# A change to a kernel

A Trainium2 kernel in raw Bass. Each change is traced through the code before it is run; then its result is given, and at the end why.

## The inputs

From the reference program:

~~~python
D_MODEL = 1024
BATCH = 1
SEQ = 256
DEPTH = 2
F32 = jnp.float32
N_EVEN = (DEPTH + 1) // 2
N_ODD = DEPTH // 2
EPS = 1e-6
ROPE_THETA = 500000.0
HG_DIM = 128
HG_WIDTH = D_MODEL // 2
HG_HEADS = HG_WIDTH // HG_DIM
HG_CHUNK = 64
NSA_HD = 64
NSA_WIDTH = D_MODEL // 2
NSA_HEADS = NSA_WIDTH // NSA_HD
NSA_KV = 2
CMP_LEN = 32
CMP_STRIDE = 16
CMP_HIDDEN = 256
SEL_LEN = 64
SEL_TOPN = 8
NSA_WINDOW = 512
NSA_QBLOCK = 64
FORCE_BONUS = 1e4
SWA_HD = 64
SWA_HEADS = D_MODEL // SWA_HD
SWA_KV = 2
SWA_WINDOW = 128
SWA_QBLOCK = 128
N_GROUPS = 4
EXP_PER_GROUP = 8
N_EXPERTS = N_GROUPS * EXP_PER_GROUP
TOP_K = 2
EXPERT_FF = 512
MOE_BLOCK = 256
EV_PROJ = 4 * HG_WIDTH + NSA_WIDTH + 6 * NSA_KV * NSA_HD + 3 * NSA_HEADS
OD_PROJ = SWA_HEADS * SWA_HD + 2 * SWA_KV * SWA_HD
kernel_name = 'hybrid_hgrn2_nsa_swa_hmoe'
~~~

The reference program's inputs, by name, type and shape:

~~~text
x: float32 [1, 256, 1024]
ev_norm: float32 [1, 1024]
ev_w_in: float32 [1, 1024, 3352]
hg_lb_logits: float32 [2, 512]
hg_out_gain: float32 [1, 128]
nsa_q_gain: float32 [1, 64]
nsa_k_gain: float32 [1, 3, 64]
nsa_cmp_pe: float32 [1, 2, 32, 64]
nsa_cmp_w1: float32 [1, 2, 2048, 256]
nsa_cmp_w2: float32 [1, 2, 256, 64]
ev_w_out: float32 [1, 1024, 1024]
od_norm: float32 [1, 1024]
od_w_in: float32 [1, 1024, 1280]
swa_q_gain: float32 [1, 64]
swa_k_gain: float32 [1, 64]
swa_sinks: float32 [1, 16]
od_w_out: float32 [1, 1024, 1024]
moe_norm: float32 [2, 1024]
moe_w_grp: float32 [2, 1024, 4]
moe_b_grp: float32 [2, 4]
moe_w_exp: float32 [2, 1024, 32]
moe_b_exp: float32 [2, 32]
moe_w_gate: float32 [2, 32, 1024, 512]
moe_w_up: float32 [2, 32, 1024, 512]
moe_w_down: float32 [2, 32, 512, 1024]
~~~

## The kernel

This version passes the check below. Parts that the changes do not touch are left out, as marked.

~~~python
from contextlib import ExitStack
import numpy as np
import concourse.bass as bass
from concourse import mybir
P = 128
S = 256
TT = S // P
D = 1024
KD = D // P
EPS = 1e-6
HG_H, HG_D = 4, 128
HGW = HG_H * HG_D
HD = 64
NH, NG = 8, 2
CMP_LEN, CMP_STRIDE, CMP_HID = 32, 16, 256
NCMP = S // CMP_STRIDE - CMP_LEN // CMP_STRIDE + 1
SW_H, SW_G = 16, 2
N_EXP, N_GRP, FF = 32, 4, 512
NR = N_GRP + N_EXP
CAP = 32
QE = 4
QUADS = N_EXP // QE
MAXP = S // CAP
CW = 4096
NRING, NSIDE = 7, 4
NSLOT = NRING + NSIDE
EV_CHUNKS, OD_CHUNKS = 11, 5
QC = 3 * QE
# ... lines 29 to 31 left out
N_CHUNKS = MOE1 + QC * QUADS
DONE_ODD = EV_CHUNKS
DONE_MOE = (EV_CHUNKS, EV_CHUNKS + OD_CHUNKS)
TWICE = 7
MOE_SLOT = ((4, 5, 6, 0, 1, TWICE, 8, 2, 3, 9, 10, TWICE), (2, 3, 4, 5, 6, TWICE, 8, 0, 1, 9, 10, TWICE))
ODD_SLOT = (4, 5, 6, 0, 1)
EARLY = 4
THETA = 500000.0
NEG = -1.0e30
LN_EXP, SILU = "natural_log_exp_and_others", "silu_and_others"
LEVELS = 9
THR = CAP
def even_slot(c):
    return c % NRING
def loads_before(slot, layer):
    even = len([c for c in range(EV_CHUNKS) if even_slot(c) == slot])
    return even + (1 if layer == 1 and slot in ODD_SLOT else 0)
def columns(parts):
    at, out = 0, {}
    for name, n in parts:
        out[name] = (at, at + n)
        at += n
    return out, at
SMALL, SMALL_N = columns([
# ... lines 56 to 59 left out
SMALL_FIRST = SMALL["lb"][1]
TABLE, TABLE_N = columns([
# ... lines 62 to 64 left out
def build(nc, weights, small, table, x_in, out):
    F, I32 = mybir.dt.float32, mybir.dt.int32
    ALU, ACT, AX = mybir.AluOpType, mybir.ActivationFunctionType, mybir.AxisListType
    ctx = ExitStack()
    with ctx:
        def sb(name, shape, dt=F):
            return ctx.enter_context(nc.sbuf_tensor(name, shape, dt))
        def sem(name):
            return ctx.enter_context(nc.semaphore(name))
        ring = sb("ring", [P, NRING, CW])
        SM = sb("SM", [P, SMALL_N])
        TB = sb("TB", [P, TABLE_N])
        x = sb("x", [P, TT, D])
        xn = sb("xn", [P, TT, D])
        probT = sb("probT", [P, 2, 1024])
# ... lines 80 to 90 left out
        def piece(shape, names, **sizes):
            nonlocal at
            n = int(np.prod(shape))
            at += n
            return side[3][:, at - n:at].rearrange("p (%s) -> p %s" % (names, names), **sizes)
# ... lines 96 to 102 left out
        scr = sb("scr", [P, TT * 12 * HD])
# ... lines 104 to 109 left out
        PS = ctx.enter_context(nc.psum_tensor("PS", [P, 8, 512], F))
# ... lines 111 to 130 left out
        flat = heads[:, :, :, :].rearrange("p a h d -> p (a h d)")
        kcd = flat[0:16, 768:1024].rearrange("p (g r d) -> p g r d", g=2, r=2)
        pc = flat[:, 1024:1280].rearrange("p (a h n) -> p a h n", a=TT, h=NH)
        rt = flat[:, 1280:1280 + 5 * TT * N_EXP].rearrange("p (r a e) -> p r a e", r=5, a=TT)
        lg = flat[:, 1280 + 5 * TT * N_EXP:1280 + 5 * TT * N_EXP + TT * NR].rearrange("p (a n) -> p a n", a=TT)
        gatherT = probT[:, 0, :].rearrange("p (k c) -> p k c", k=KD)
        yq = probT[:, 1, :]
        scr6 = scr[:, :].rearrange("p (b a c) -> p b a c", b=6, a=2)
        silu, hid, hidT = scr6[:, 0, :, :], scr6[:, 1, :, :], scr6[:, 2, :, :]
        pick, pickw = scr6[:, 3, :, :], scr6[:, 4, :, :]
        pickT = scr[:, 5 * S:6 * S]
        def buffer(n):
            return ring[:, n, :] if n < NRING else side[n - NRING][:, :]
        def sm(name, parts=P):
            return SM[0:parts, SMALL[name][0]:SMALL[name][1]]
        def tb(name, parts=P):
            return TB[0:parts, TABLE[name][0]:TABLE[name][1]]
        ident = tb("id")
        ST, _ = columns([("ssq", 2), ("var", 2), ("rs", 2), ("nt", 8), ("eps", 1), ("lbm", 4), ("lbe", 8),
# ... lines 150 to 154 left out
        def s(name, parts=P):
            return st[0:parts, ST[name][0]:ST[name][1]]
# ... lines 157 to 159 left out
        chunk_done = sem("chunk_done")
# ... lines 161 to 190 left out
        routed, grp_shift, grp_exp, e2_shift, e2_exp = (sem("routed"), sem("grp_shift"), sem("grp_exp"),
                                                        sem("e2_shift"), sem("e2_exp"))
        chosen, ranked, route_ready = sem("chosen"), sem("ranked"), sem("route_ready")
        m_pick, m_pickw_turned, m_pickT = sem("m_pick"), sem("m_pickw_turned"), sem("m_pickT")
        m_gathered, m_gatherT = sem("m_gathered"), sem("m_gatherT")
        m_silu, m_hid, m_hid_turned, m_hidT = sem("m_silu"), sem("m_hid"), sem("m_hid_turned"), sem("m_hidT")
        m_y, m_comb, m_acc = sem("m_y"), sem("m_comb"), [sem(f"m_acc{t}") for t in range(TT)]
        m_onehot, m_lowered = sem("m_onehot"), sem("m_lowered")
        stored = sem("stored")
        even_units = [(0, b, t, h0, n) for t, h0, n in ((0, 0, 8), (1, 0, 4), (1, 4, 4)) for b in range(2)]
        odd_units = [(1, 0, t, h0, n) for t, h0, n in
                     ((0, 0, 8), (0, 8, 8), (1, 0, 4), (1, 4, 4), (1, 8, 4), (1, 12, 4))]
        units = even_units + odd_units
# ... lines 204 to 211 left out
        def key_slot(u, h):
            layer, b = units[u][0:2]
            return 2 * b + h // 4 if layer == 0 else h // 8
        def width(u):
            return P if units[u][2] == 0 else S
        def scores_at(u, j):
            w = width(u)
            return PS[:, j * w // 512, j * w % 512:j * w % 512 + w]
        def out_bank(u, j):
            return 4 + j // 4 if units[u][2] == 0 else 4 + u % 2
        block = ctx.enter_context(nc.Block())
        @block.sync
        def _(sp):
            for t in range(TT):
                sp.dma_start(x[:, t, :], x_in[t * P:(t + 1) * P, :]).then_inc(x_loaded[t], 16)
            def load(slot, source):
                return sp.dma_start(buffer(slot), source).then_inc(w_landed[slot], 16)
            def quads(base, first, layer):
                done, slots = DONE_MOE[layer], MOE_SLOT[layer]
                at = 0 if first is None else first
                def row(j, i):
                    return weights[bass.ds(base + j + QC * (i % QUADS), 1)].rearrange("a p n -> p (a n)")
                def again(j, i):
                    sp.wait_ge(chunk_done, done - QC + QC * i + (QC if j == 5 else j + 1))
                    load(slots[j], row(j, i))
                def last_of(i):
                    sp.wait_ge(chunk_done, done + 6 - QC + QC * i)
                    load(TWICE, row(QC - 1, i + QUADS - 1))
                sp.wait_ge(route_ready, layer + 1)
                end = sp.value_load(loop_end[0:1, layer:layer + 1], min_val=QUADS * (layer + 1),
                                    max_val=QUADS * MAXP * (layer + 1))
                for j in range(EARLY):
                    again(j, at + 1)
                last_of(at + 1)
                for j in range(EARLY, QC - 1):
                    again(j, at + 1)
                with sp.Fori(at + 2, end) as i:
                    last_of(i)
                    for j in range(QC - 1):
                        again(j, i)
                last_of(end)
                return end
            for c in range(EV_CHUNKS):
                if c >= NRING:
                    sp.wait_ge(chunk_done, c - NRING + 1)
                load(even_slot(c), weights[c])
            free0 = [(chunk_done, 5), (chunk_done, 6), (chunk_done, 7), (chunk_done, 8), (chunk_done, 9),
                     (cat_ready, 1), (scored, U1), (chunk_done, 10), (chunk_done, 11), (routed, 1), (m_pick, 1)]
            for j, (free, count) in enumerate(free0):
                sp.wait_ge(free, count)
                if free is routed:
                    sp.wait_ge(ssq_ready, 2 * TT)
                load(MOE_SLOT[0][j], weights[MOE0 + j])
            end0 = quads(MOE0, None, 0)
            for k in range(OD_CHUNKS):
                sp.wait_ge(chunk_done, DONE_ODD - QC + QC * end0 + k + 1)
                load(ODD_SLOT[k], weights[ODD0 + k])
            odd = DONE_ODD + QC * end0
            free1 = [(chunk_done, odd - 4), (chunk_done, odd - 3), (chunk_done, odd + 1), (chunk_done, odd + 2),
                     (chunk_done, odd + 3), (chunk_done, odd), (scored, len(units)), (chunk_done, odd + 4),
                     (chunk_done, odd + 5), (routed, 2), (m_pick, end0 + 2)]
            for j, (free, count) in enumerate(free1):
                sp.wait_ge(free, count)
                if free is routed:
                    sp.wait_ge(ssq_ready, 4 * TT)
                load(MOE_SLOT[1][j], weights[MOE1 + j])
            end1 = quads(MOE1, end0, 1)
            for t in range(TT):
                sp.wait_ge(m_acc[t], end1 * 2)
                sp.dma_start(out[t * P:(t + 1) * P, :], x[:, t, :]).then_inc(stored, 16)
            sp.wait_ge(stored, 16 * TT)
        @block.gpsimd
        def _(pool):
            pool.memset(s("eps"), EPS).then_inc(zeroed, 1)
            pool.wait_ge(zeroed, 1)
            pool.memset(scT[:, :, :, :], 0.0).then_inc(zeroed, 1)
            pool.wait_ge(zeroed, 2)
            pool.memset(lrest, 0.0).then_inc(zeroed, 1)
            pool.wait_ge(zeroed, 3)
            pool.memset(kT_lo[64:P, :, :], 0.0).then_inc(zeroed, 1)
            pool.wait_ge(zeroed, 4)
            pool.memset(kT_hi[0:64, :, :], 0.0).then_inc(zeroed, 1)
            pool.wait_ge(zeroed, 5)
            pool.memset(v1[:, :, :, HD:HD + 1], 1.0).then_inc(zeroed, 1)
            pool.wait_ge(zeroed, 6)
            pool.memset(hck[:, :, :, :], 0.0).then_inc(zeroed, 1)
            pool.wait_ge(zeroed, 7)
            pool.memset(hcv[:, :, :, :, :], 0.0).then_inc(zeroed, 1)
            pool.wait_ge(zeroed, 8)
            pool.memset(kcT[:, :, :, :], 0.0).then_inc(zeroed, 1)
            pool.wait_ge(zeroed, 9)
            pool.memset(pc32[:, :, :, :], 0.0).then_inc(zeroed, 1)
            pool.wait_ge(zeroed, 10)
            pool.memset(blocks[:, :, :, :, :], 0.0).then_inc(zeroed, 1)
            n = 0
            for lv in range(1, LEVELS - 1):
                m = 1 << (lv - 1)
                a = lsum.rearrange("p h (n b m) -> p (h n) b m", b=2, m=m)
                r = lrest.rearrange("p h (n b m) -> p (h n) b m", b=2, m=m)
                nb = HG_H * S // (2 * m)
                pool.wait_ge(decay_ready, lv)
                pool.tensor_tensor(r[:, :, 0, :], r[:, :, 0, :], a[:, :, 1, m - 1:m].broadcast_to([P, nb, m]),
                                   ALU.add).then_inc(pool_step, 1)
                n += 1
                pool.wait_ge(pool_step, n)
                pool.tensor_tensor(a[:, :, 1, :], a[:, :, 1, :], a[:, :, 0, m - 1:m].broadcast_to([P, nb, m]),
                                   ALU.add).then_inc(sums_ready, 1)
                pool.wait_ge(sums_ready, lv)
            for t in range(TT):
                pool.wait_ge(hgate_ready, t + 1)
                pool.tensor_tensor(hgate[:, t, :].rearrange("p (h d) -> p h d", h=HG_H),
                                   hgate[:, t, :].rearrange("p (h d) -> p h d", h=HG_H),
                                   sm("hgg").unsqueeze(1).broadcast_to([P, HG_H, HG_D]),
                                   ALU.mult).then_inc(hgate_gained, 1)
            pool.wait_ge(hT_turned, 2 * TT * 2 + 1)
            pool.memset(kT_lo[64:P, :, :], 0.0).then_inc(zeroed, 1)
            pool.wait_ge(zeroed, 12)
            pool.memset(kT_hi[0:64, :, :], 0.0).then_inc(zeroed, 1)
            pool.wait_ge(zeroed, 13)
            pool.memset(v1[:, :, :, HD:HD + 1], 1.0).then_inc(zeroed, 1)
        @block.tensor
        def _(pe):
            def landed(c):
                pe.wait_ge(w_landed[even_slot(c)], 16 * (c // NRING + 1))
                return buffer(even_slot(c))
            def odd_landed(k, iters):
                slot = ODD_SLOT[k]
                pe.wait_ge(w_landed[slot], 16 * (loads_before(slot, 0) + 1) + 16 * iters)
                return buffer(slot)
            def moe_landed(layer, i, j):
                slot = MOE_SLOT[layer][j]
                if slot == TWICE:
                    pe.wait_ge(w_landed[slot], 32 * i + (16 if j == 5 else 32))
                else:
                    pe.wait_ge(w_landed[slot], 16 * (loads_before(slot, layer) + 1) + 16 * i)
                return buffer(slot)
            def turn_tokens(u, t, half, iters=None):
                if u == 0:
                    if t == 0:
                        pe.wait_ge(ident_loaded, 16)
                    pe.wait_ge(xn_ready, t + 1)
                elif u == 2:
                    pe.wait_ge(m_acc[t], iters * 2)
                else:
                    pe.wait_ge(x_ready, 2 * TT * (u // 2) + 2 * t + half + 1)
                source = x if u else xn
                for k in range(4 * half, 4 * half + 4):
                    tr = pe.transpose(PS[:, 2 * t + half, (k % 4) * P:(k % 4 + 1) * P],
                                      source[:, t, k * P:(k + 1) * P], ident)
                tr.then_inc(hT_turned, 1)
            def hT_complete(u, t, half):
                pe.wait_ge(hT_halves[half], TT * u + t + 1)
            def project(w, bank, t, n, ks=range(KD)):
                for k in ks:
                    mm = pe.matmul(PS[:, bank, 0:n], hT[:, k, t * P:(t + 1) * P], w[:, k, 0:n],
                                   start=(k == 0), stop=(k == KD - 1))
                return mm
            def project_T(w, bank0):
                for h in range(HG_H):
                    for k in range(KD):
                        mm = pe.matmul(PS[:, bank0 + h // 2, (h % 2) * S:(h % 2 + 1) * S],
                                       w[:, k, h * P:(h + 1) * P], hT[:, k, :],
                                       start=(k == 0), stop=(k == KD - 1))
                return mm
            def cols(w):
                return w.rearrange("p (k n) -> p k n", k=KD)
# ... lines 378 to 397 left out
            def scores(u):
                if u >= 1:
                    pe.wait_ge(masked, u)
                _, _, t, h0, n = units[u]
                for j in range(n):
                    h = h0 + j
                    kT = kT_hi if h % 2 else kT_lo
                    mm = pe.matmul(scores_at(u, j), qT[:, h // 2, t * P:(t + 1) * P],
                                   kT[:, key_slot(u, h), 0:width(u)], start=True, stop=True)
                mm.then_inc(scored, 1)
            def turn_probs(u):
                pe.wait_ge(exped, u + 1)
                if u >= 1:
                    pe.wait_ge(probT_ready, u)
                for c in range(8):
                    mm = pe.transpose(PS[:, 2 + c // 4, (c % 4) * P:(c % 4 + 1) * P],
                                      prob[:, u % 2, c * P:(c + 1) * P], ident)
                mm.then_inc(prob_turned, 1)
# ... lines 416 to 428 left out
            def turn_queries(q, bank):
                t, lo = groups[q][0:2]
                pe.wait_ge(heads_ready, q + 1)
                for p_ in range(4):
                    mm = pe.transpose(PS[:, bank, p_ * P:(p_ + 1) * P],
                                      heads[:, t, lo + 2 * p_:lo + 2 * p_ + 2, :].rearrange("p a d -> p (a d)"), ident)
                mm.then_inc(q_turned, 1)
            def turn_keys(layer):
                ks, kb = (4, 2) if layer == 0 else (2, 0)
                pe.wait_ge(heads_ready, TT if layer == 0 else G1 + TT)
                for k in range(ks):
                    for t in range(TT):
                        mm = pe.transpose(PS[:, kb + k // 2, (k % 2) * S + t * P:(k % 2) * S + (t + 1) * P],
                                          kdup[:, t, k, :, :].rearrange("p a d -> p (a d)"), ident)
                mm.then_inc(k_turned, 1)
            def keys_read(layer):
                pe.wait_ge(kT_dve, layer + 1)
                pe.wait_ge(kT_act, layer + 1)
                if layer == 1:
                    pe.wait_ge(zeroed, 14)
            def turn_cat(layer, t):
                pe.wait_ge(cat_ready, TT * layer + t + 1)
                b = 0 if t else 6
                for k in range(KD):
                    tr = pe.transpose(PS[:, b + k // 4, (k % 4) * P:(k % 4 + 1) * P],
                                      cat[:, t, k * P:(k + 1) * P], ident)
                tr.then_inc(cat_turned, 1)
            def out_projection(layer, t, half, c, iters, ks=range(KD)):
                w = cols(landed(c + half) if layer == 0 else odd_landed(c + half, iters))
                if half == 0:
                    pe.wait_ge(catT_ready, 2 * (TT * layer + t + 1))
                mm = project(w, (4 if t else 6) + half, t, 512, ks)
                if KD - 1 in ks:
                    mm.then_inc(chunk_done if t else out_done, 1)
            def heads_of(w, q, n):
                return project(w, groups[q][4], groups[q][0], n)
# ... lines 465 to 606 left out
            out_projection(0, 0, 1, 9, None, range(KD // 2, KD))
            def router(layer, c, iters):
                out_projection(layer, 1, 0, c, iters)
                u = 2 * layer + 1
# ... lines 611 to 627 left out
                pe.matmul(PS[:, 7, 0:32], tb("tri"), m[:, 0, :], start=True, stop=True)
                pe.matmul(PS[:, 7, 32:64], tb("tri"), m[:, 1, :], start=True, stop=False)
                pe.matmul(PS[:, 7, 32:64], tb("ones"), m[:, 0, :], start=False, stop=True)
                pe.matmul(PS[:, 7, 64:96], tb("ones"), m[:, 0, :], start=True, stop=False)
                pe.matmul(PS[:, 7, 64:96], tb("ones"), m[:, 1, :], start=False, stop=True).then_inc(ranked, 1)
            def quad(layer, i):
                pe.wait_ge(m_onehot, i + 1 + layer)
                for half in range(2):
                    for k in range(4):
                        for t in range(TT):
                            d = 4 * half + k
                            mm = pe.matmul(PS[:, half, k * P:(k + 1) * P], xn[:, t, d * P:(d + 1) * P],
                                           pick[:, t, :], start=(t == 0), stop=(t == TT - 1))
                    mm.then_inc(m_gathered, 1)
                    if half == 0:
                        pe.wait_ge(m_pick, i + 1 + layer)
                        for t in range(TT):
                            tr = pe.transpose(PS[:, 2, t * P:(t + 1) * P], pickw[:, t, :], ident)
                        tr.then_inc(m_pickw_turned, 1)
                pe.wait_ge(m_pickT, i + 1)
                for e in range(QE):
                    b = 2 + e % 2
                    tok = slice(e * CAP, (e + 1) * CAP)
                    for up in range(2):
                        w = cols(moe_landed(layer, i, 3 * e + up))
                        for k in range(KD):
                            if e == 0 and up == 0 and k % 4 == 0:
                                pe.wait_ge(m_gatherT, 2 * i + 1 + k // 4)
                            for f in range(4):
                                mm = pe.matmul(PS[f * CAP:(f + 1) * CAP, b, up * P:(up + 1) * P],
                                               gatherT[:, k, tok], w[:, k, f * P:(f + 1) * P],
                                               start=(k == 0), stop=(k == KD - 1))
                        mm.then_inc(chunk_done, 1)
                    pe.wait_ge(m_hid, QE * i + e + 1)
                    pe.transpose(PS[:, b, 2 * P:3 * P], hid[:, e % 2, :], ident).then_inc(m_hid_turned, 1)
                    w = moe_landed(layer, i, 3 * e + 2).rearrange("p (f n) -> p f n", f=4)
                    pe.wait_ge(m_hidT, QE * i + e + 1)
                    for f in range(4):
                        for q in range(4):
                            mm = pe.matmul(PS[q * CAP:(q + 1) * CAP, 4 + e % 2, 0:256],
                                           hidT[:, e % 2, f * CAP:(f + 1) * CAP],
                                           w[:, f, q * 256:(q + 1) * 256], start=(f == 0), stop=(f == 3))
                    mm.then_inc(chunk_done, 1)
                pe.wait_ge(m_y, 2 * QE * i + 2 * QE)
                for n in range(4):
                    t, half = n // 2, n % 2
                    if n >= 2:
                        pe.wait_ge(m_acc[0], 2 * i + n - 1)
                    pe.matmul(PS[:, 6 + n % 2, :], pickT[:, t * P:(t + 1) * P],
                              yq[:, half * 512:(half + 1) * 512], start=True, stop=True).then_inc(m_comb, 1)
            def experts(layer, first):
                quad(layer, first)
                pe.wait_ge(route_ready, layer + 1)
                end = pe.value_load(loop_end[0:1, layer:layer + 1], min_val=QUADS * (layer + 1),
                                    max_val=QUADS * MAXP * (layer + 1))
                with pe.Fori(first + 1, end) as i:
                    quad(layer, i)
                return end
# ... lines 686 to 740 left out
        def _(act):
            steps = [0]
            def link(ins):
                steps[0] += 1
                ins.then_inc(act_step, 1)
                act.wait_ge(act_step, steps[0])
            def banks(b, n):
                return PS[:, b:b + n, :].rearrange("p b c -> p (b c)")
            def rsqrt(dst, src, done, scale=1.0, bias=0.0):
                link(act.activation(dst, src, ACT.Ln, bias=bias, scale=scale))
                act.activation(dst, dst, ACT.Exp, scale=-0.5).then_inc(done, 1)
            def norm(u, t, iters=None):
                if u == 0:
                    act.wait_ge(x_loaded[t], 16)
                    if t == 0:
                        act.wait_ge(zeroed, 1)
                elif u == 2:
                    act.wait_ge(m_acc[t], iters * 2)
                else:
                    act.wait_ge(x_ready, 2 * TT * (u // 2) + 2 * t + 2)
                act.activation(prob[:, t, :], x[:, t, :], ACT.Square,
                               accum_out=s("ssq")[:, t:t + 1]).then_inc(ssq_ready, 1)
                act.wait_ge(ssq_ready, TT * u + t + 1)
                rsqrt(s("rs")[:, t:t + 1], s("ssq")[:, t:t + 1], rs_ready, 1.0 / D, s("eps"))
            def evacuate_hT(u, t):
                if u == 0 and t == 0:
                    act.wait_ge(small_loaded, 16)
                half = 1 - u % 2
                act.wait_ge(hT_turned, 2 * TT * u + 2 * t + half + 1)
                g = sm("g%d" % u)
                for k in range(4 * half, 4 * half + 4):
                    ins = act.activation(hT[:, k, t * P:(t + 1) * P], PS[:, 2 * t + half, (k % 4) * P:(k % 4 + 1) * P],
                                         ACT.Copy, scale=g[:, k:k + 1])
                ins.then_inc(hT_halves[half], 1)
            act.dma_start(TB[:, 0:P], table[:, 0:P]).then_inc(ident_loaded, 16)
            act.dma_start(SM[:, 0:SMALL_FIRST], small[:, 0:SMALL_FIRST]).then_inc(small_loaded, 16)
            act.preload_act_table_set(LN_EXP)
            norm(0, 0)
            act.dma_start(TB[:, P:TABLE_N], table[:, P:TABLE_N]).then_inc(tables_loaded, 16)
            act.dma_start(SM[:, SMALL_FIRST:SMALL_N], small[:, SMALL_FIRST:SMALL_N]).then_inc(tables_loaded, 16)
            norm(0, 1)
# ... lines 782 to 787 left out
            hkf = hk[:, :, :].rearrange("p h t -> p (h t)")
            act.activation(hkf, banks(4, 2), ACT.Sigmoid, scale=-1.0).then_inc(keep_ready, 1)
            link(act.activation(probT[:, 0, :], banks(4, 2), ACT.Sigmoid))
            act.preload_act_table(ACT.Ln)
# ... lines 792 to 795 left out
            link(ins)
            act.activation(s("rcp")[:, 0:1], s("eps"), ACT.Copy).then_inc(logf_ready, 1)
            act.preload_act_table_set(LN_EXP)
            act.wait_ge(chunk_done, 2)
            act.activation(hq[:, :, :].rearrange("p h t -> p (h t)"), banks(6, 2), ACT.Copy).then_inc(hq_ready, 1)
            def decays(lv):
                m = 1 << (lv - 1)
                if lv == 1:
                    act.wait_ge(zeroed, 3)
                else:
                    act.wait_ge(mixed_ready, lv - 1)
                    act.wait_ge(sums_ready, lv - 1)
                a = lsum.rearrange("p h (n b m) -> p (h n) b m", b=2, m=m)
                r = lrest.rearrange("p h (n b m) -> p (h n) b m", b=2, m=m)
                d = decay.rearrange("p (n b m) -> p n b m", b=2, m=m)
                act.activation(d[:, :, 0, :], r[:, :, 0, :], ACT.Exp)
                act.activation(d[:, :, 1, :], a[:, :, 1, :], ACT.Exp).then_inc(decay_ready, 1)
# ... lines 813 to 826 left out
            def head_rsqrt(q):
                act.wait_ge(head_ssq, q + 1)
                n = groups[q][2] - groups[q][1]
                c = 8 * (q % 4)
                rsqrt(s("hr")[:, c:c + n], s("hs")[:, c:c + n], head_rs)
            def evacuate_queries(n, q, bank):
                act.wait_ge(q_turned, n)
                t, lo = groups[q][0:2]
                act.activation(qT[:, lo // 2:lo // 2 + 4, t * P:(t + 1) * P],
                               PS[:, bank, :].rearrange("p (a t) -> p a t", a=4), ACT.Copy).then_inc(q_read, 1)
            def evacuate_keys(layer):
                ks, kb = (4, 2) if layer == 0 else (2, 0)
                act.wait_ge(k_turned, layer + 1)
                act.activation(kT_hi[64:P, 0:ks, :].rearrange("p a t -> p (a t)"),
                               PS[64:P, kb:kb + ks // 2, :].rearrange("p b c -> p (b c)"),
                               ACT.Copy).then_inc(kT_act, 1)
            def exps(u):
                act.wait_ge(shifted, u + 1)
                n, b = units[u][4], u % 2
                w = width(u)
                if units[u][0] == 1:
                    es = s("es")[:, 8 * (u % 4):8 * (u % 4) + n]
                    act.activation(es, es, ACT.Exp, scale=HD ** -0.5)
                for j in range(n):
                    pr = prob[:, b, j * w:(j + 1) * w]
                    ins = act.activation(pr, pr, ACT.Exp, bias=s("nm")[:, 8 * b + j:8 * b + j + 1], scale=HD ** -0.5)
                ins.then_inc(exped, 1)
            def evacuate_probs(u):
                act.wait_ge(prob_turned, u + 1)
                act.activation(probT[:, u % 2, :], banks(2, 2), ACT.Copy).then_inc(probT_ready, 1)
            def evacuate_cat(layer, t):
                act.wait_ge(cat_turned, TT * layer + t + 1)
                act.activation(hT[:, 4:8, t * P:(t + 1) * P],
                               PS[:, 1 if t else 7, :].rearrange("p (k t) -> p k t", k=4),
                               ACT.Copy).then_inc(catT_ready, 1)
            decays(1)
            act.wait_ge(zeroed, 6)
# ... lines 864 to 869 left out
            act.wait_ge(chunk_done, 4)
            act.activation(hidden_parts, PS[:, 5, 0:S], ACT.Copy).then_inc(gate_parts_ready, 1)
            decays(4)
            act.wait_ge(gates_done, 1)
# ... lines 874 to 883 left out
            act.wait_ge(chunk_done, 7)
            act.activation(hidden_parts, PS[:, 5, 0:CMP_HID], ACT.Copy).then_inc(cmp_parts, 1)
            act.wait_ge(cmp_hid, 1)
            act.wait_ge(zeroed, 8)
# ... lines 888 to 896 left out
            act.wait_ge(hv_done, 1)
            act.activation(hv[:, 0, :], PS[:, 4, :], ACT.Copy).then_inc(hv_ready, 1)
            decays(8)
            act.wait_ge(kc_ssq, 1)
# ... lines 901 to 904 left out
            act.wait_ge(chunk_done, 8)
            act.activation(hv[:, 1, :], PS[:, 4, :], ACT.Copy).then_inc(hv_ready, 1)
            exps(0)
            act.wait_ge(cmp_shift, 1)
# ... lines 909 to 919 left out
            act.activation(pcT[:, :, :, :].rearrange("p g a t -> p (g a t)"), PS[:, 5, :],
                           ACT.Copy).then_inc(pcT_ready, 1)
            evacuate_probs(1)
            exps(2)
            exps(3)
            act.wait_ge(hg_o, 1)
            act.activation(osq, banks(6, 2), ACT.Square).then_inc(hg_sq, 1)
            evacuate_probs(2)
            act.wait_ge(hg_ssq, 1)
# ... lines 929 to 935 left out
            def router(layer):
                evacuate_cat(layer, 1)
                norm(2 * layer + 1, 0)
                evacuate_hT(2 * layer + 1, 0)
                evacuate_hT(2 * layer + 1, 1)
                norm(2 * layer + 1, 1)
                act.wait_ge(grp_shift, layer + 1)
                act.activation(s("ge"), s("ge"), ACT.Exp).then_inc(grp_exp, 1)
                act.wait_ge(e2_shift, layer + 1)
                act.activation(s("e2"), s("e2"), ACT.Exp).then_inc(e2_exp, 1)
            def products_done(layer, i, j):
                act.wait_ge(chunk_done, DONE_MOE[layer] + j + 1 + QC * i)
            def quad(layer, i):
                act.wait_ge(m_pickw_turned, i + 1)
                act.activation(pickT[:, :], PS[:, 2, 0:S], ACT.Copy).then_inc(m_pickT, 1)
                for e in range(QE):
                    products_done(layer, i, 3 * e + 1)
                    act.activation(silu[:, e % 2, :], PS[:, 2 + e % 2, 0:P], ACT.Silu).then_inc(m_silu, 1)
                    products_done(layer, i, 3 * e + 2)
                    for q in range(2):
                        ins = act.activation(yq[e * CAP:(e + 1) * CAP, q * 256:(q + 1) * 256],
                                             PS[q * CAP:(q + 1) * CAP, 4 + e % 2, 0:256], ACT.Copy)
                    ins.then_inc(m_y, 1)
            def experts(layer, first):
                act.preload_act_table_set(SILU)
                quad(layer, first)
                act.wait_ge(route_ready, layer + 1)
                end = act.value_load(loop_end[0:1, layer:layer + 1], min_val=QUADS * (layer + 1),
                                     max_val=QUADS * MAXP * (layer + 1))
                with act.Fori(first + 1, end) as i:
                    quad(layer, i)
                return end
# ... lines 968 to 1008 left out
        def _(dve):
            steps = [0]
            def link(ins):
                steps[0] += 1
                ins.then_inc(dve_step, 1)
                dve.wait_ge(dve_step, steps[0])
            def tt(o, a, b, op):
                return dve.tensor_tensor(o, a, b, op)
            def last(ap, n):
                return ap.unsqueeze(len(ap.shape)).broadcast_to(list(ap.shape) + [n])
            def mid(ap, n):
                return ap.unsqueeze(1).broadcast_to([ap.shape[0], n, ap.shape[1]])
            def banks(b, n):
                return PS[:, b:b + n, :].rearrange("p b c -> p (b c)")
            def mean(v, n, done):
                dve.tensor_scalar(v, v, 1.0 / n, EPS, ALU.mult, ALU.add).then_inc(done, 1)
            def refine(y, v, tmp):
                link(dve.scalar_tensor_tensor(tmp, y, -0.5, v, ALU.mult, ALU.mult))
                link(tt(tmp, tmp, y, ALU.mult))
                link(dve.scalar_tensor_tensor(y, tmp, 1.5, y, ALU.add, ALU.mult))
            def norm(u, t):
                dve.wait_ge(ssq_ready, TT * u + t + 1)
                link(dve.tensor_scalar(s("var")[:, t:t + 1], s("ssq")[:, t:t + 1], 1.0 / D, EPS, ALU.mult, ALU.add))
                dve.wait_ge(rs_ready, TT * u + t + 1)
                refine(s("rs")[:, t:t + 1], s("var")[:, t:t + 1], s("nt")[:, t:t + 1])
                if u == 2:
                    dve.tensor_copy(s("var")[:, t:t + 1], s("rs")[:, t:t + 1]).then_inc(rs_refined, 1)
                else:
                    dve.tensor_scalar(xn[:, t, :], x[:, t, :], s("rs")[:, t:t + 1], None,
                                      ALU.mult).then_inc(xn_ready, 1)
            def evacuate_hT(u, t):
                half = u % 2
                dve.wait_ge(hT_turned, 2 * TT * u + 2 * t + half + 1)
                g = sm("g%d" % u)[:, 4 * half:4 * half + 4]
                tt(hT[:, 4 * half:4 * half + 4, t * P:(t + 1) * P],
                   PS[:, 2 * t + half, :].rearrange("p (k t) -> p k t", k=4), last(g, P),
                   ALU.mult).then_inc(hT_halves[half], 1)
# ... lines 1046 to 1063 left out
            def mix(lv):
                m = 1 << (lv - 1)
                def v(ap):
                    return ap.rearrange("p (n b m) -> p n b m", b=2, m=m)
                dve.wait_ge(decay_ready, lv)
                if lv >= 2:
                    dve.wait_ge(lvl_done, lv)
                hkf = hk[:, :, :].rearrange("p h t -> p (h t)")
                hqf = hq[:, :, :].rearrange("p h t -> p (h t)")
                tt(v(mixed)[:, :, 0, :], v(hkf)[:, :, 0, :], v(decay)[:, :, 0, :], ALU.mult)
                tt(v(mixed)[:, :, 1, :], v(hqf)[:, :, 1, :], v(decay)[:, :, 1, :], ALU.mult).then_inc(mixed_ready, 1)
            def take(lv):
                dve.wait_ge(lvl_done, lv + 1)
                if lv == 0:
                    dve.wait_ge(zeroed, 2)
                    dve.wait_ge(tables_loaded, 32)
                if lv == LEVELS - 1:
                    dve.tensor_copy(sc01[:, :, :].rearrange("p h t -> p (h t)"), PS[:, 6, :]).then_inc(lvl_read, 1)
                    return
                mask = tb("id") if lv == 0 else tb("lvl")[:, (lv - 1) * P:lv * P]
                dve.copy_predicated(scT[:, :, :, :].rearrange("p h a t -> p (h a) t"),
                                    mid(mask.bitcast(I32), HG_H * TT),
                                    banks(6, 2).rearrange("p (c t) -> p c t", t=P)).then_inc(lvl_read, 1)
            def rope(dst, src, cos, sin, t1, t2):
                a, b = src[..., 0:8], src[..., 8:16]
                tt(t1[0], a, cos, ALU.mult)
                tt(t1[1], b, sin, ALU.mult)
                tt(t2[0], b, cos, ALU.mult)
                link(tt(t2[1], a, sin, ALU.mult))
                tt(dst[..., 0:8], t1[0], t1[1], ALU.subtract)
                return tt(dst[..., 8:16], t2[0], t2[1], ALU.add)
            def head_sums(q):
                n = groups[q][2] - groups[q][1]
                c = 8 * (q % 4)
                dve.wait_ge(head_sq, q + 1)
                link(dve.tensor_reduce(s("hs")[:, c:c + n], squares[:, 0:n * HD].rearrange("p (h d) -> p h d", h=n),
                                       AX.X, ALU.add))
                mean(s("hs")[:, c:c + n], HD, head_ssq)
# ... lines 1102 to 1120 left out
            def evacuate_keys(layer):
                ks, kb = (4, 2) if layer == 0 else (2, 0)
                dve.wait_ge(k_turned, layer + 1)
                dve.tensor_copy(kT_lo[0:64, 0:ks, :].rearrange("p a t -> p (a t)"),
                                PS[0:64, kb:kb + ks // 2, :].rearrange("p b c -> p (b c)")).then_inc(kT_dve, 1)
# ... lines 1126 to 1274 left out
            def evacuate_cat(layer, t):
                dve.wait_ge(cat_turned, TT * layer + t + 1)
                dve.tensor_copy(hT[:, 0:4, t * P:(t + 1) * P],
                                PS[:, 0 if t else 6, :].rearrange("p (k t) -> p k t", k=4)).then_inc(catT_ready, 1)
            def add_mixer(layer, t, first_chunk, iters):
                for half in range(2):
                    if t == 0:
                        dve.wait_ge(out_done, 2 * layer + half + 1)
                    else:
                        n = first_chunk + half + 1
                        dve.wait_ge(chunk_done, n if iters is None else iters * QC + n)
                    xs = x[:, t, half * 512:(half + 1) * 512]
                    tt(xs, xs, PS[:, (4 if t else 6) + half, :], ALU.add).then_inc(x_ready, 1)
            evacuate_cat(0, 0)
            finish(3)
# ... lines 1290 to 1293 left out
            def first_of_max(logits, top, rev, key, keymax):
                for t in range(TT):
                    ins = dve.scalar_tensor_tensor(key[:, t, :], logits[:, t, :], top[:, t:t + 1], rev,
                                                   ALU.is_equal, ALU.mult)
                link(ins)
                link(dve.tensor_reduce(keymax, key, AX.X, ALU.max))
            def pick_quad(q, n):
                rk = rank[:, :, bass.ds(QE * q, QE)]
                pk = pick[:, :, :].rearrange("p a (e c) -> p a e c", e=QE)
                iota = tb("iota").unsqueeze(1).unsqueeze(1).broadcast_to([P, TT, QE, CAP])
                tt(pk, last(rk, CAP), iota, ALU.is_equal).then_inc(m_onehot, 1)
                dve.wait_ge(m_onehot, n)
                tt(pickw[:, :, :].rearrange("p a (e c) -> p a e c", e=QE), pk,
                   last(wexp[:, :, bass.ds(QE * q, QE)], CAP), ALU.mult).then_inc(m_pick, 1)
                dve.tensor_scalar(rk, rk, float(-CAP), None, ALU.add).then_inc(m_lowered, 1)
                dve.wait_ge(m_lowered, n)
            def router(layer, first_chunk, iters, build):
                evacuate_cat(layer, 1)
                add_mixer(layer, 0, first_chunk, iters)
# ... lines 1313 to 1372 left out
                if layer == 1:
                    link(tt(lf, lf, loop_f[:, 0:1], ALU.add))
                dve.tensor_copy(loop_end[0:1, layer:layer + 1], lf[0:1, :]).then_inc(route_ready, 1)
            def quad(layer, i):
                g = sm("g%d" % (2 * layer + 1))
                for half in range(2):
                    dve.wait_ge(m_gathered, 2 * i + half + 1)
                    tt(gatherT[:, 4 * half:4 * half + 4, :], PS[:, half, :].rearrange("p (k c) -> p k c", k=4),
                       last(g[:, 4 * half:4 * half + 4], P), ALU.mult).then_inc(m_gatherT, 1)
                pick_quad((i + 1) % QUADS, i + 2 + layer)
                for e in range(QE):
                    b = 2 + e % 2
                    dve.wait_ge(m_silu, QE * i + e + 1)
                    tt(hid[:, e % 2, :], silu[:, e % 2, :], PS[:, b, P:2 * P], ALU.mult).then_inc(m_hid, 1)
                    dve.wait_ge(m_hid_turned, QE * i + e + 1)
                    dve.tensor_copy(hidT[:, e % 2, :], PS[:, b, 2 * P:3 * P]).then_inc(m_hidT, 1)
                    dve.wait_ge(chunk_done, DONE_MOE[layer] + 3 * e + 3 + QC * i)
                    for q in range(2, 4):
                        ins = dve.tensor_copy(yq[e * CAP:(e + 1) * CAP, q * 256:(q + 1) * 256],
                                              PS[q * CAP:(q + 1) * CAP, 4 + e % 2, 0:256])
                    ins.then_inc(m_y, 1)
                for n in range(4):
                    dve.wait_ge(m_comb, 4 * i + n + 1)
                    xs = x[:, n // 2, (n % 2) * 512:(n % 2 + 1) * 512]
                    tt(xs, xs, PS[:, 6 + n % 2, :], ALU.add).then_inc(m_acc[n // 2], 1)
            def experts(layer, first):
                quad(layer, first)
                dve.wait_ge(route_ready, layer + 1)
                end = dve.value_load(loop_end[0:1, layer:layer + 1], min_val=QUADS * (layer + 1),
                                     max_val=QUADS * MAXP * (layer + 1))
                with dve.Fori(first + 1, end) as i:
                    quad(layer, i)
                return end
# ... lines 1406 to 1440 left out
def chunked(w):
    n = w.shape[1]
    w = np.pad(w, ((0, 0), (0, -n % 512)))
    return w.reshape(KD, P, -1, 512).transpose(2, 1, 0, 3).reshape(-1, P, CW)
def rows(v):
    return np.broadcast_to(np.asarray(v).reshape(1, -1), (P, np.asarray(v).size))
# ... lines 1447 to 1482 left out
def kernel(**inputs):
# ... lines 1484 to 1503 left out
    for layer, base in ((0, MOE0), (1, MOE1)):
# ... lines 1505 to 1511 left out
    def col(v):
        return v.reshape(-1, P).T
# ... lines 1514 to 1522 left out
    for layer in range(2):
# ... lines 1524 to 1530 left out
    args = [nc.dram_tensor(n, v.shape, mybir.dt.float32, kind="ExternalInput").ap() for n, v in arrays.items()]
    args.append(nc.dram_tensor("out", (S, D), mybir.dt.float32, kind="ExternalOutput").ap())
# ... lines 1533 to 1536 left out
~~~

## The check

Each version is built for the chip and then run in the instruction-level simulator with its race detector on. The run must end, and the outputs must be finite and agree with the reference within bounds. A version can fail by a data race, a semaphore race, a deadlock, NaN or inf, wrong values, a read of memory that it has not written, or a refusal by the build. The simulator fills memory that was never written with NaN and refuses most reads of bytes that still belong to an earlier tile. The race detector takes semaphore waits and drains, with what follows from them, as order. Queue order serves between TensorE's matmuls and transposes, except in the row-tile case below; on another engine it does not order a compute instruction's write after an earlier compute instruction's read, whatever the distance. It also counts as data races, when nothing orders them, two engines on one PSUM bank and 32-partition quadrant, reads included; two matmuls from different row tiles of one tiling mode into one bank and quadrant; and two Pool instructions in which different Q7 cores both read or both write the same 16 partitions, the cores being counted from each operand's start partition. A wait on an engine's compute instruction covers its earlier compute instructions. Most reads of SBUF or PSUM bytes last written under another tensor's name are refused, padding included.

## Change 1, to the kernel above

~~~diff
--- before.py
+++ after.py
@@ -134,11 +134,13 @@
         rt = flat[:, 1280:1280 + 5 * TT * N_EXP].rearrange("p (r a e) -> p r a e", r=5, a=TT)
         lg = flat[:, 1280 + 5 * TT * N_EXP:1280 + 5 * TT * N_EXP + TT * NR].rearrange("p (a n) -> p a n", a=TT)
         gatherT = probT[:, 0, :].rearrange("p (k c) -> p k c", k=KD)
-        yq = probT[:, 1, :]
+        yq = probT[:, 1, :].rearrange("p (e n) -> p e n", e=QE)
         scr6 = scr[:, :].rearrange("p (b a c) -> p b a c", b=6, a=2)
         silu, hid, hidT = scr6[:, 0, :, :], scr6[:, 1, :, :], scr6[:, 2, :, :]
         pick, pickw = scr6[:, 3, :, :], scr6[:, 4, :, :]
-        pickT = scr[:, 5 * S:6 * S]
+        pickT = TB[:, TABLE["lvl"][0]:TABLE["lvl"][0] + QE * S].rearrange("p (e t) -> p e t", e=QE)
+        assert TABLE["lvl"][0] + QE * S <= TABLE["window"][0]
+        OUT_BANK = (0, 1, 6, 7)
         def buffer(n):
             return ring[:, n, :] if n < NRING else side[n - NRING][:, :]
         def sm(name, parts=P):
@@ -194,7 +196,7 @@
         m_pick, m_pickw_turned, m_pickT = sem("m_pick"), sem("m_pickw_turned"), sem("m_pickT")
         m_gathered, m_gatherT = sem("m_gathered"), sem("m_gatherT")
         m_silu, m_hid, m_hid_turned, m_hidT = sem("m_silu"), sem("m_hid"), sem("m_hid_turned"), sem("m_hidT")
-        m_y, m_comb, m_acc = sem("m_y"), sem("m_comb"), [sem(f"m_acc{t}") for t in range(TT)]
+        m_y, m_comb, m_acc = sem("m_y"), sem("m_comb"), [sem(f"m_acc{q}") for q in range(4)]
         m_onehot, m_lowered = sem("m_onehot"), sem("m_lowered")
         stored = sem("stored")
         even_units = [(0, b, t, h0, n) for t, h0, n in ((0, 0, 8), (1, 0, 4), (1, 4, 4)) for b in range(2)]
@@ -276,10 +278,11 @@
                     sp.wait_ge(ssq_ready, 4 * TT)
                 load(MOE_SLOT[1][j], weights[MOE1 + j])
             end1 = quads(MOE1, end0, 1)
-            for t in range(TT):
-                sp.wait_ge(m_acc[t], end1 * 2)
-                sp.dma_start(out[t * P:(t + 1) * P, :], x[:, t, :]).then_inc(stored, 16)
-            sp.wait_ge(stored, 16 * TT)
+            for q in range(4):
+                sp.wait_ge(m_acc[q], end1)
+                sp.dma_start(out[:, q * 256:(q + 1) * 256].rearrange("(a p) n -> p a n", p=P),
+                             x[:, :, q * 256:(q + 1) * 256]).then_inc(stored, 16)
+            sp.wait_ge(stored, 16 * 4)
         @block.gpsimd
         def _(pool):
             pool.memset(s("eps"), EPS).then_inc(zeroed, 1)
@@ -351,7 +354,7 @@
                         pe.wait_ge(ident_loaded, 16)
                     pe.wait_ge(xn_ready, t + 1)
                 elif u == 2:
-                    pe.wait_ge(m_acc[t], iters * 2)
+                    pe.wait_ge(m_acc[2 * half + 1], iters)
                 else:
                     pe.wait_ge(x_ready, 2 * TT * (u // 2) + 2 * t + half + 1)
                 source = x if u else xn
@@ -631,20 +634,40 @@
                 pe.matmul(PS[:, 7, 64:96], tb("ones"), m[:, 0, :], start=True, stop=False)
                 pe.matmul(PS[:, 7, 64:96], tb("ones"), m[:, 1, :], start=False, stop=True).then_inc(ranked, 1)
             def quad(layer, i):
+                def turn_picks():
+                    pe.wait_ge(m_pick, i + 1 + layer)
+                    if not started:
+                        pe.wait_ge(m_y, QE * i)
+                    for e in range(QE):
+                        for t in range(TT):
+                            c = (e * TT + t) * P
+                            for q in range(4):
+                                tr = pe.matmul(PS[q * CAP:(q + 1) * CAP, 4 + c // 512, c % 512:c % 512 + P],
+                                               pickw[:, t, e * CAP:(e + 1) * CAP], ident, start=True, stop=True)
+                    tr.then_inc(m_pickw_turned, 1)
+                def combine(e):
+                    pe.wait_ge(m_y, QE * i + e + 1)
+                    if e == 0:
+                        pe.wait_ge(route_ready, layer + 1)
+                        if not started:
+                            pe.wait_ge(m_acc[3], i)
+                    for t in range(TT):
+                        for q in range(4):
+                            r = slice(q * CAP, (q + 1) * CAP)
+                            mm = pe.matmul(PS[:, OUT_BANK[q], t * 256:(t + 1) * 256], pickT[r, e, t * P:(t + 1) * P],
+                                           yq[r, e, :], start=(e == 0 and t == 0), stop=(e == QE - 1),
+                                           skip_group_check=True)
+                            if (e, t) == (QE - 1, TT - 1):
+                                mm.then_inc(m_comb, 1)
+                started = isinstance(i, int) and i == 0
                 pe.wait_ge(m_onehot, i + 1 + layer)
                 for half in range(2):
                     for k in range(4):
                         for t in range(TT):
                             d = 4 * half + k
-                            mm = pe.matmul(PS[:, half, k * P:(k + 1) * P], xn[:, t, d * P:(d + 1) * P],
+                            mm = pe.matmul(PS[:, 2 + half, k * P:(k + 1) * P], xn[:, t, d * P:(d + 1) * P],
                                            pick[:, t, :], start=(t == 0), stop=(t == TT - 1))
                     mm.then_inc(m_gathered, 1)
-                    if half == 0:
-                        pe.wait_ge(m_pick, i + 1 + layer)
-                        for t in range(TT):
-                            tr = pe.transpose(PS[:, 2, t * P:(t + 1) * P], pickw[:, t, :], ident)
-                        tr.then_inc(m_pickw_turned, 1)
-                pe.wait_ge(m_pickT, i + 1)
                 for e in range(QE):
                     b = 2 + e % 2
                     tok = slice(e * CAP, (e + 1) * CAP)
@@ -658,9 +681,15 @@
                                                gatherT[:, k, tok], w[:, k, f * P:(f + 1) * P],
                                                start=(k == 0), stop=(k == KD - 1))
                         mm.then_inc(chunk_done, 1)
+                    if e == 0:
+                        turn_picks()
+                    else:
+                        combine(e - 1)
                     pe.wait_ge(m_hid, QE * i + e + 1)
                     pe.transpose(PS[:, b, 2 * P:3 * P], hid[:, e % 2, :], ident).then_inc(m_hid_turned, 1)
                     w = moe_landed(layer, i, 3 * e + 2).rearrange("p (f n) -> p f n", f=4)
+                    if e == 0:
+                        pe.wait_ge(m_pickT, i + 1)
                     pe.wait_ge(m_hidT, QE * i + e + 1)
                     for f in range(4):
                         for q in range(4):
@@ -668,13 +697,7 @@
                                            hidT[:, e % 2, f * CAP:(f + 1) * CAP],
                                            w[:, f, q * 256:(q + 1) * 256], start=(f == 0), stop=(f == 3))
                     mm.then_inc(chunk_done, 1)
-                pe.wait_ge(m_y, 2 * QE * i + 2 * QE)
-                for n in range(4):
-                    t, half = n // 2, n % 2
-                    if n >= 2:
-                        pe.wait_ge(m_acc[0], 2 * i + n - 1)
-                    pe.matmul(PS[:, 6 + n % 2, :], pickT[:, t * P:(t + 1) * P],
-                              yq[:, half * 512:(half + 1) * 512], start=True, stop=True).then_inc(m_comb, 1)
+                combine(QE - 1)
             def experts(layer, first):
                 quad(layer, first)
                 pe.wait_ge(route_ready, layer + 1)
@@ -755,7 +778,7 @@
                     if t == 0:
                         act.wait_ge(zeroed, 1)
                 elif u == 2:
-                    act.wait_ge(m_acc[t], iters * 2)
+                    act.wait_ge(m_acc[3], iters)
                 else:
                     act.wait_ge(x_ready, 2 * TT * (u // 2) + 2 * t + 2)
                 act.activation(prob[:, t, :], x[:, t, :], ACT.Square,
@@ -946,16 +969,15 @@
             def products_done(layer, i, j):
                 act.wait_ge(chunk_done, DONE_MOE[layer] + j + 1 + QC * i)
             def quad(layer, i):
-                act.wait_ge(m_pickw_turned, i + 1)
-                act.activation(pickT[:, :], PS[:, 2, 0:S], ACT.Copy).then_inc(m_pickT, 1)
                 for e in range(QE):
                     products_done(layer, i, 3 * e + 1)
                     act.activation(silu[:, e % 2, :], PS[:, 2 + e % 2, 0:P], ACT.Silu).then_inc(m_silu, 1)
+                    if e == 0:
+                        act.wait_ge(m_pickw_turned, i + 1)
+                        act.activation(pickT[:, :, :].rearrange("p e t -> p (e t)"), banks(4, 2),
+                                       ACT.Copy).then_inc(m_pickT, 1)
                     products_done(layer, i, 3 * e + 2)
-                    for q in range(2):
-                        ins = act.activation(yq[e * CAP:(e + 1) * CAP, q * 256:(q + 1) * 256],
-                                             PS[q * CAP:(q + 1) * CAP, 4 + e % 2, 0:256], ACT.Copy)
-                    ins.then_inc(m_y, 1)
+                    act.activation(yq[:, e, :], PS[:, 4 + e % 2, 0:256], ACT.Copy).then_inc(m_y, 1)
             def experts(layer, first):
                 act.preload_act_table_set(SILU)
                 quad(layer, first)
@@ -1377,24 +1399,21 @@
                 g = sm("g%d" % (2 * layer + 1))
                 for half in range(2):
                     dve.wait_ge(m_gathered, 2 * i + half + 1)
-                    tt(gatherT[:, 4 * half:4 * half + 4, :], PS[:, half, :].rearrange("p (k c) -> p k c", k=4),
+                    tt(gatherT[:, 4 * half:4 * half + 4, :], PS[:, 2 + half, :].rearrange("p (k c) -> p k c", k=4),
                        last(g[:, 4 * half:4 * half + 4], P), ALU.mult).then_inc(m_gatherT, 1)
-                pick_quad((i + 1) % QUADS, i + 2 + layer)
                 for e in range(QE):
                     b = 2 + e % 2
                     dve.wait_ge(m_silu, QE * i + e + 1)
                     tt(hid[:, e % 2, :], silu[:, e % 2, :], PS[:, b, P:2 * P], ALU.mult).then_inc(m_hid, 1)
                     dve.wait_ge(m_hid_turned, QE * i + e + 1)
                     dve.tensor_copy(hidT[:, e % 2, :], PS[:, b, 2 * P:3 * P]).then_inc(m_hidT, 1)
-                    dve.wait_ge(chunk_done, DONE_MOE[layer] + 3 * e + 3 + QC * i)
-                    for q in range(2, 4):
-                        ins = dve.tensor_copy(yq[e * CAP:(e + 1) * CAP, q * 256:(q + 1) * 256],
-                                              PS[q * CAP:(q + 1) * CAP, 4 + e % 2, 0:256])
-                    ins.then_inc(m_y, 1)
-                for n in range(4):
-                    dve.wait_ge(m_comb, 4 * i + n + 1)
-                    xs = x[:, n // 2, (n % 2) * 512:(n % 2 + 1) * 512]
-                    tt(xs, xs, PS[:, 6 + n % 2, :], ALU.add).then_inc(m_acc[n // 2], 1)
+                    if e == 1:
+                        dve.wait_ge(m_pickw_turned, i + 1)
+                        pick_quad((i + 1) % QUADS, i + 2 + layer)
+                for q in range(4):
+                    dve.wait_ge(m_comb, 4 * i + q + 1)
+                    xs = x[:, :, q * 256:(q + 1) * 256]
+                    tt(xs, xs, PS[:, OUT_BANK[q], :].rearrange("p (a n) -> p a n", a=TT), ALU.add).then_inc(m_acc[q], 1)
             def experts(layer, first):
                 quad(layer, first)
                 dve.wait_ge(route_ready, layer + 1)
~~~

### Trace

1. The diff, hunk by hunk.
- `yq` becomes [128, 4, 256] on `probT[:, 1, :]`. `pickT` moves from `scr` to 1024 columns of `TB` starting at `lvl`, with an assert against `window`. `OUT_BANK = (0, 1, 6, 7)` is new.
- `m_acc` becomes four semaphores, one per 256-column block of `x`.
- SP stores four column blocks, each waiting for `m_acc[q]` at `end1`, then for `stored` at 64.
- PE `turn_tokens(2, ...)` waits for `m_acc[2 * half + 1]`.
- PE `quad`: the gather goes to banks 2 and 3. `turn_picks` makes 32 matmuls into banks 4 and 5, and `combine(e)` makes 8 matmuls of 32 rows into banks 0, 1, 6, 7. The old tail is removed.
- ACT `norm(2, t)` waits for `m_acc[3]`. ACT `quad` copies `pickT` after the first silu and copies all of `yq[:, e, :]`.
- DVE `quad` reads the gather from banks 2 and 3, calls `pick_quad` after e=1, drops its half of `yq`, and adds per q.

2. Index check of the combine. The down projection puts token c, model column q*256+n, at partition q*32+c, column n of bank `4 + e % 2`. ACT copies it unchanged to `yq[:, e, :]`. `turn_picks` forms `pickw[:, t, e*CAP:(e+1)*CAP]`.T @ `ident`, which is [32 slots, 128 tokens], once per quadrant q. Its column is c = (2e+t)*128: e=0,1 fill bank 4 columns 0 to 511, and e=2,3 fill bank 5. The flat copy of `banks(4, 2)` puts this at e*256+t*128, which is `pickT[r, e, t * P:(t + 1) * P]`. Each combine matmul sums over 32 slots, and over e the 128 slots of the quad. The output is tokens by 256 columns at `t * 256`, and DVE adds it to `x[:, :, q*256:(q+1)*256]`. The values match.

3. Does the single `start` per bank lose a sum? For bank `OUT_BANK[q]`: (e=0, t=0) has start=True, so the bits of the whole 2 KiB bank clear in all four quadrants (the Trainium skill, PSUM). (e=0, t=1) has start=False on columns 256 to 511, whose bits are clear, so it overwrites. e=1 to 3 add to both halves. No second start falls in that bank within the quad, since gather, turns and products use banks 2 to 5. The sums survive.

4. Row tiles. The operands of q start at partition 32q in both `pickT` and `yq`, positions that the Trainium skill's TensorE page allows, 96 included. Row tile q writes only bank `OUT_BANK[q]`, so no two row tiles meet in a bank. `turn_picks` contracts over 128 partitions and varies only the column tile, which may share a bank.

5. Banks 2 and 3. Is the gather written over a live product? Before the next gather PE has passed `pe.wait_ge(m_hidT, QE * i + e + 1)` for e=2 (bank 2) and e=3 (bank 3). `m_hidT` follows the `hid` product, which follows `m_silu`, so all readers are done. Then e=0 writes bank 2 at k=0 after `m_gatherT` at 2i+1, the read of bank 2. Bank 3 may still be read then, but bank 3 is written only at e=1, after the wait at k=4 for 2i+2. In the first quad of a layer both banks last held `turn_tokens` output for t=1, and the evacuations into `hT` precede the router products that lead to `m_onehot`. Closed.

6. Banks 4 and 5. For i=0 `turn_picks` waits for `m_pick` at 1. The DVE adds of `add_mixer` that read these banks come before it. For i=3 it waits for `m_y` at 12: three quads of four copies, all read. ACT then reads both banks, and PE waits for `m_pickT` at i+1 before the down product of e=0. The down product of e=2 (bank 4) follows `combine(1)`, which waits for `m_y` at 4i+2. That of e=3 (bank 5) follows `combine(2)` at 4i+3. No write meets a reader.

7. Banks 0, 1, 6, 7. The first combine of a layer waits for `route_ready`, so DVE has finished with bank 7, where ranks and counts are. Bank 6 was read by the mixer add and then held the router's products, which DVE reads before it raises `route_ready`. Banks 0 and 1 held `cat` and token transposes, which PE had to see evacuated. Later combines wait for `m_acc[3]` at i. DVE raises `m_acc[0]` to `m_acc[3]` in order, so all four banks are read. In layer 1 the first i is end0 and the count is end0 already. While DVE adds bank 0, PE finishes other banks or gathers into 2 and 3.

8. Is there a cycle at e=0? PE: gate, up, turns, wait `m_hid`. ACT: silu, then waits for the turns, then copies. DVE needs only `m_silu`. PE then turns `hid`, waits for `m_pickT` and `m_hidT`, and does the down product. ACT copies `yq` after chunk_done rises to the third product. At e=1 PE does gate and up, then `combine(0)` with `m_y` at 4i+1, which ACT reaches without needing anything later. DVE at e=1 waits for `m_pickw_turned` at i+1, issued at e=0. At the end `combine(3)` waits for 4i+4. No cycle.

9. `pick_quad` later in the quad. The new `pick` and `pickw` must not overtake PE's reads. `dve.wait_ge(m_pickw_turned, i + 1)` comes after the gather and all turns in PE order, and matmuls complete in order. The counts stay i+2+layer: quad 0 of layer 0 gives 2, which quad 1 asks for as i+1+0. The last quad of layer 0 gives end0+1, and the router of layer 1 gives end0+2. SP's `(m_pick, end0 + 2)` still agrees.

10. SBUF reuse. ACT writes `pickT` of quad i+1 after turns issued behind `combine(3)` of quad i. It writes `yq[:, 0, :]` after a later down product, so the old reads are over. DVE's `x` read in quad i+1 follows its write in quad i: `pick_quad` waits on later DVE instructions, and PE's `m_acc[3]` wait also closes it. The `silu` write lost the `m_pickw_turned` wait in front of it, but `products_done` follows PE's `m_onehot` and `m_gatherT` waits, so earlier users of `scr` on DVE are covered.

11. `TB` reuse. The printed `take` uses seven masks of 128, so 896 columns, and `pickT` takes 1024. The 128 after that lie before `window` by the assert. Which table owns them is in the omitted `TABLE` list, and whether layer 1 reads it is in other omitted lines. If it were `iota`, `tri`, `ones` or a layer-1 mask, values would break; no printed line shows that. The masks' DVE reads precede `m_pick`, hence the ACT write. The bytes remain under the name `TB`.

12. Between layers and at the end. Token half 0 needs columns 0 to 511, blocks 0 and 1, and `m_acc[1]` covers both. It also frees banks 0 and 1, which `turn_tokens` writes for t=0. Half 1 waits for `m_acc[3]`, which frees 6 and 7 too. ACT's whole-row square waits for `m_acc[3]`. Each `m_acc[q]` rises once per quad, so `end1` is its final value. `m_comb` rises by 4 per quad, and DVE waits for 4i+q+1, up to 4i+4. The store view "(a p) n -> p a n" pairs a with `x`'s token tile, and 4*16 is the sum waited for.

13. Weighing. Banks, counts, row tiles and indices close on printed lines. The riskiest new access is the combine into banks 0, 1, 6, 7, closed by `pe.wait_ge(route_ready, layer + 1)` and `pe.wait_ge(m_acc[3], i)`. What remains is the unseen owner of the 128 table columns past `lvl`, which the assert against `window` bounds but does not name. The forecast is that the version passes.

Verdict before the run: it passes the check (chance of passing: 80 in 100).

### Result

The version passed the check. It also gave the right result on a Trainium2 chip.

## Why change 1 passed

A near version was refused by the build:

~~~text
negative_wait: it waits on a semaphore against a negative constant, or a register that may be negative, for which a chip waits for ever: leave such a wait out: ['PE_tmp_2341', 'SP_tmp_643', 'SP_tmp_647', 'SP_tmp_651']
~~~

From that version to this one:

~~~diff
--- before.py
+++ after.py
@@ -197,5 +197,5 @@
         m_gathered, m_gatherT = sem("m_gathered"), sem("m_gatherT")
         m_silu, m_hid, m_hid_turned, m_hidT = sem("m_silu"), sem("m_hid"), sem("m_hid_turned"), sem("m_hidT")
-        m_y, m_comb, m_acc = sem("m_y"), sem("m_comb"), sem("m_acc")
+        m_y, m_comb, m_acc = sem("m_y"), sem("m_comb"), [sem(f"m_acc{q}") for q in range(4)]
         m_onehot, m_lowered = sem("m_onehot"), sem("m_lowered")
         stored = sem("stored")
@@ -280,5 +280,5 @@
             end1 = quads(MOE1, end0, 1)
             for q in range(4):
-                sp.wait_ge(m_acc, end1 * 4 - 3 + q)
+                sp.wait_ge(m_acc[q], end1)
                 sp.dma_start(out[:, q * 256:(q + 1) * 256].rearrange("(a p) n -> p a n", p=P),
                              x[:, :, q * 256:(q + 1) * 256]).then_inc(stored, 16)
@@ -355,5 +355,5 @@
                     pe.wait_ge(xn_ready, t + 1)
                 elif u == 2:
-                    pe.wait_ge(m_acc, iters * 4 - 2 + 2 * half)
+                    pe.wait_ge(m_acc[2 * half + 1], iters)
                 else:
                     pe.wait_ge(x_ready, 2 * TT * (u // 2) + 2 * t + half + 1)
@@ -651,5 +651,5 @@
                         pe.wait_ge(route_ready, layer + 1)
                         if not started:
-                            pe.wait_ge(m_acc, 4 * i)
+                            pe.wait_ge(m_acc[3], i)
                     for t in range(TT):
                         for q in range(4):
@@ -779,5 +779,5 @@
                         act.wait_ge(zeroed, 1)
                 elif u == 2:
-                    act.wait_ge(m_acc, iters * 4)
+                    act.wait_ge(m_acc[3], iters)
                 else:
                     act.wait_ge(x_ready, 2 * TT * (u // 2) + 2 * t + 2)
@@ -1414,5 +1414,5 @@
                     dve.wait_ge(m_comb, 4 * i + q + 1)
                     xs = x[:, :, q * 256:(q + 1) * 256]
-                    tt(xs, xs, PS[:, OUT_BANK[q], :].rearrange("p (a n) -> p a n", a=TT), ALU.add).then_inc(m_acc, 1)
+                    tt(xs, xs, PS[:, OUT_BANK[q], :].rearrange("p (a n) -> p a n", a=TT), ALU.add).then_inc(m_acc[q], 1)
             def experts(layer, first):
                 quad(layer, first)
~~~

The likeliest break was a reused PSUM bank. `pe.wait_ge(route_ready, layer + 1)` and `pe.wait_ge(m_acc[3], i)` stand before the only `start=True` combine matmul of each bank in `OUT_BANK` within a quad (in the very first quad the first of them alone), and the DVE adds raise `m_acc[0]` to `m_acc[3]` in order. Every bank has then been read. By the Trainium skill's PSUM page that start clears the bank's bits once, so the second token half overwrites and later experts add.

The near version shows a build rule, stated by the message: no wait against a negative constant or a register that may be negative. With one `m_acc`, SP waited for `end1 * 4 - 3 + q`, whose offsets for q = 0 to 3 are -3, -2, -1 and 0. PE waited for `iters * 4 - 2 + 2 * half`, with offsets -2 and 0. Three SP offsets and one distinct PE offset are negative, which matches three SP names and one PE name. The message does not name the lines, so this pairing is likely.

The printed bounds give end0 at least 8 and end1 at least 16, so the values would be at least 30 and 61. The refusal therefore seems to rest on what the builder can bound; a chip run of that version is not run. One semaphore per block turns these waits into plain `end1` and `iters`, with nothing subtracted.

The trace in hindsight. The forecast was right. Steps 3, 7 and 12 decided it: one start per bank, `m_acc[3]` before reuse, and block counts equal to the quad count. Recounted: 32 turn matmuls, 8 combine matmuls per expert, `m_y` at 12 for i=3, seven masks of 128 making 896 columns, `m_pick` at end0+2. 

Step 11 rested on the left-out `TABLE` list and other left-out lines; the pass settles that overwriting the 128 columns beyond the masks did no harm in this run. Steps 5 and 7 leaned partly on left-out router lines for the first quad of a layer. Step 12 found the final counts right but did not consider the sign of a wait value, which this version never puts at risk.

To carry over. When a semaphore's waits are rewritten around a register loop count, check that the constants beside the register do not sum to less than zero: the build may refuse such a value as possibly negative even where the loaded bounds keep it positive. A wait such as `done - QC + QC * i + j + 1` passes, since its constants sum to zero or more.
